# A change to a kernel

A Trainium2 kernel in Tile. Each change is traced through the code before it is run; then its result is given, and at the end why.

## The inputs

From the reference program:

~~~python
D_MODEL = 1024
BATCH = 1
SEQ = 512
DEPTH = 1
CHUNK = 64
HEAD_DIM = 64
N_HEADS_SB = 4
N_HEADS_CH = 8
CONV_CH = 256
CONV_WIDTH = 3
N_PREV_CHUNKS = 8
BAND = (N_PREV_CHUNKS + 1) * CHUNK
REL_CLIP = 128
Q_BLOCK = 128
D_SB = N_HEADS_SB * HEAD_DIM
D_CH = N_HEADS_CH * HEAD_DIM
D_MIX = D_SB + D_CH + CONV_CH
D_IN = 3 * D_SB + 3 * D_CH + 3 * CONV_CH
N_OUT_GROUPS = D_MIX // HEAD_DIM
D_FF = ((8 * D_MODEL // 3 + 255) // 256) * 256
EPS = 1e-6
CONV_CH_2 = D_MODEL
CONV_WIDTH_2 = 31
N_Q_HEADS = 16
N_KV_HEADS = 2
GROUP = N_Q_HEADS // N_KV_HEADS
ATTN_W = N_Q_HEADS * HEAD_DIM
KV_W = N_KV_HEADS * HEAD_DIM
WINDOW = 128
BLOCK = 128
ROPE_THETA = 10000.0
PEER_HEADS = 8
N_KEYS = 128
N_EXPERTS = N_KEYS * N_KEYS
PEER_DKEY = 256
PEER_DHALF = PEER_DKEY // 2
PEER_TOPK = 16
PEER_CHUNK = 128
IN_COLS = 2 * CONV_CH_2 + ATTN_W + 2 * KV_W + 2 * D_MODEL
NEG = -1e30
_drawn_inputs = setup_inputs
def setup_inputs(seed=0):
    out = dict(first_inputs(seed))
    for name, value in second_inputs(seed + 1).items():
        if name != "x":
            out[name + "_2"] = value
    return out
def setup_inputs(seed=0):
    import zlib
    import numpy as np
    out = dict(_drawn_inputs(seed))
    spreads = {}
    factors = {'q_norm_w': 4.404,
     'k_norm_w': 5.506,
     'out_norm_w': 3.567,
     'ffn_norm_w': 4.873,
     'norm1_g_2': 8.0,
     'b_in_2': 8.0,
     'conv_b_2': 64.0,
     'conv_ln_g_2': 64.0,
     'conv_ln_b_2': 64.0,
     'attn_sinks_2': 200.0,
     'norm2_g_2': 64.0,
     'final_g_2': 23.037}
    for name, (base, spread) in spreads.items():
        noise = np.random.default_rng([zlib.crc32(name.encode()), seed]).standard_normal(out[name].shape)
        drawn = base * np.exp(spread * noise) if base else spread * noise
        out[name] = __import__('jax').numpy.asarray(drawn.astype(out[name].dtype))
    for name, factor in factors.items():
        out[name] = (out[name] * factor).astype(out[name].dtype)
    return out
~~~

## The kernel

This version passes the check below. Parts that the changes do not touch are left out, as marked.

~~~python
import math
from itertools import chain
from contextlib import ExitStack
import numpy as np
import concourse.bass as bass
import concourse.tile as tile
from concourse import mybir
F32 = mybir.dt.float32
F32R = mybir.dt.float32r
BF16 = mybir.dt.bfloat16
I32 = mybir.dt.int32
U32 = mybir.dt.uint32
AF = mybir.ActivationFunctionType
ALU = mybir.AluOpType
AX = mybir.AxisListType
PSUM = bass.MemoryType.PSUM
DRAM = bass.MemoryType.DRAM
P = 128
T = 512
D = 1024
KT = 8
NB = 4
EPS = 1e-6
NEG = -1e30
NFF = 22
NOCT = 16
TBB = 5
TUNE = dict(l1=5, sb=2, l2=5, z1=3.5, zk=0.0, w1=3.0, s1=6.0, sk=0.003, p1=3.0, stag=1.0, s2=4.0, p2=2.8, r1=2.5, r2=5.0,
            o2=3.0, cv=1.0, cg=1.7, g=3.0, gy=6.0)
SEQ1 = "v012a3gggggg"
GSP = (2, 4, 6, 8)
CVG = (1, 3, 5)
PRE1 = ((0, 3, 4, 1, 2), (6, 5), (7,))
TC = 16
NTC = T // TC
NRES = 2
VORD = list(range(NOCT - 1, NOCT - 1 - NRES, -1)) + list(range(NOCT - NRES))
PAR = {}
_n = 0
for _name, _w in (("attn_norm", 8), ("out_norm", 8), ("ffn_norm", 8), ("qn", 1), ("kn", 1), ("cw1", 6),
                  ("norm1", 8), ("b_in", 42), ("cw2", 248), ("cb2", 8), ("ln_g", 8), ("ln_b", 8),
                  ("norm2", 8), ("final", 8), ("inv", 1), ("sinks", 16), ("bv", 128), ("rbc", 8)):
    PAR[_name] = (_n, _w)
    _n += _w
NPAR = _n
U_GLU = 24 + 8 + 66
NU_BASE = U_GLU + 42 + 24 + 16
class Merge:
    def __init__(self, **width):
        self.t = 0.0
        self.width = width
        self.active = []
        self.queue = {k: [] for k in width}
    def spawn(self, lane, gen):
        self.queue[lane].append(gen)
        self.fill(lane)
    def fill(self, lane):
        while self.queue[lane] and sum(e[2] == lane for e in self.active) < self.width[lane]:
            self.active.append([self.t, self.queue[lane].pop(0), lane])
    def side(self, lanes=None):
        s = min((e for e in self.active if lanes is None or e[2] in lanes), key=lambda e: e[0])
        self.t = max(self.t, s[0])
        try:
            cost, gap = next(s[1])
        except StopIteration:
            self.active.remove(s)
            self.fill(s[2])
            return
        self.t += cost
        s[0] = self.t + gap
    def drain(self, lanes):
        while any(e[2] in lanes for e in self.active):
            self.side()
    def run(self, gen):
        out = []
        def top():
            out.append((yield from gen))
        for cost in top():
            if isinstance(cost, tuple):
                self.drain(cost)
                continue
            if callable(cost):
                while not cost():
                    self.side()
                continue
            self.t += cost
            while self.active and min(e[0] for e in self.active) <= self.t:
                self.side()
        return out[0]
def body(tc, a, upto=None, auto=False):
    nc = tc.nc
    V, S, G, PE = nc.vector, nc.scalar, nc.gpsimd, nc.tensor
    with ExitStack() as ctx:
        if not auto:
            ctx.enter_context(tc.manual_schedule())
        def mkpool(stack, name, **k):
            return stack.enter_context(tc.tile_pool(name=name, bufs=1, **k))
        cst = mkpool(ctx, "cst")
        wp = mkpool(ctx, "wp")
        hx = mkpool(ctx, "hx")
        ap = mkpool(ctx, "ap")
        def slot(name, dt=F32):
            return ap.tile([P, KT, T], dt, tag="slot", name=name, bufs=2)
        dr = mkpool(ctx, "dr", space=DRAM)
        preload = lambda i: nc.scalar.preload_act_table_set(i)
        xT = cst.tile([P, KT, T], F32, name="xT")
        x_in = a["x_t"].rearrange("p (k t) -> p k t", k=KT)
        par = cst.tile([P, NPAR], F32, name="par")
        nc.scalar.dma_start(par, a["par"])
        nc.sync.dma_start(xT[:, 0:2], x_in[:, 0:2])
        def pc(name, i=0, n=1):
            c = PAR[name][0] + i
            return par[:, c:c + n]
        ones = cst.tile([P, P], F32, name="ones")
        V.memset(ones, 1.0)
        nones = cst.tile([P, P], F32, name="nones")
        V.memset(nones, -1.0)
        half = cst.tile([P, 64], F32, name="half")
        V.memset(half, -0.5)
        ident = cst.tile([P, P], F32, name="ident")
        G.affine_select(ident, ones, pattern=[[1, P]], base=0, channel_multiplier=-1,
                        compare_op=ALU.is_equal, fill=0.0)
        ntri = cst.tile([P, P], F32, name="ntri")
        G.affine_select(ntri, nones, pattern=[[-1, P]], base=0, channel_multiplier=1,
                        compare_op=ALU.is_ge, fill=0.0)
        AHEAD = 2
        NU = NU_BASE + 256
# ... lines 128 to 130 left out
        def src(i):
            if i < NU_BASE:
                return a["w"], i // 2
            i -= NU_BASE
            return (a["u"], i // 2) if i < 128 else (a["v"], (i - 128) // 2)
        def feed(upto_unit):
            upto_unit = min(upto_unit, NU)
            while st["split"] < upto_unit:
                i = st["split"]
                while st["dma"] < min(i + 3, NU):
                    j = st["dma"]
                    t, n = src(j)
                    raws[j // 2] = wp.tile([P, 2, D], F32, tag="raw", name=f"raw{j}", bufs=2)
                    pr_ = t[n].rearrange("p (u c) -> p u c", u=2)
                    if j == 0:
                        for e in range(2):
                            nc.sync.dma_start(raws[0][:, e], pr_[:, e])
                            nc.sync.dma_start(xT[:, 2 + 3 * e:5 + 3 * e], x_in[:, 2 + 3 * e:5 + 3 * e])
                    else:
                        nc.sync.dma_start(raws[j // 2], pr_)
                    st["dma"] += 2
                r = raws[i // 2][:, i % 2, :]
                hi = wp.tile([P, D], F32R, tag="whi", name=f"w{i}h", bufs=3)
                lo = wp.tile([P, D], F32R, tag="wlo", name=f"w{i}l", bufs=3)
# ... lines 155 to 158 left out
        def unit(ahead=AHEAD):
            i = st["use"]
            feed(i + 1 + ahead)
            st["use"] += 1
            return parts.pop(i)
        prod_n = [0]
        cur = [None]
        def prod():
            if prod_n[0] % 8 == 0:
                cur[0] = unit()
            c = (prod_n[0] % 8) * P
            prod_n[0] += 1
            return cur[0][0][:, c:c + P], cur[0][1][:, c:c + P]
        def mm3(out, lh, ll, rh, rl, first, last):
            PE.matmul(out, lh, rl, start=first, stop=False)
            PE.matmul(out, ll, rh, start=False, stop=False)
            PE.matmul(out, lh, rh, start=False, stop=last)
        pps = ExitStack()
        ctx.enter_context(pps)
        psm = mkpool(pps, "psm", space=PSUM)
        ph = ExitStack()
        ctx.enter_context(ph)
        wk = mkpool(ph, "wk")
        NT2 = 48
        def t2(name, dt=F32):
            return wk.tile([P, T], dt, tag="t2", name=name, bufs=NT2)
        def pmm(name):
            return psm.tile([P, T], F32, tag="ps", name=name, bufs=8)
        psd = pmm
        def linear(hs, name):
            o = pmm(name)
            n = len(hs)
            for k in range(n):
                lh, ll = prod()
                mm3(o, lh, ll, hs[k][0], hs[k][1], k == 0, k == n - 1)
                yield 0.65
            return o
        def split(src, name, scale=None, lo_eng=V):
            h, l = t2(name + "h", F32R), t2(name + "l", F32R)
            if scale is None:
                S.activation(h, src, AF.Copy)
                lo_eng.tensor_tensor(l, src, h.bitcast(F32), ALU.subtract)
            else:
                S.activation(h, src, AF.Copy, scale=scale)
                lo_eng.scalar_tensor_tensor(l, src, scale, h.bitcast(F32), ALU.mult, ALU.subtract)
            return h, l
        def sumsq(acc, xk, k, name, E=V):
            if k == 0:
                acc = hx.tile([P, T], F32, tag="acc", name=name + "acc")
                S.activation(acc, xk, AF.Square)
            else:
                sq = t2(f"{name}sq{k}")
                S.activation(sq, xk, AF.Square)
                E.tensor_tensor(acc, acc, sq, ALU.add)
            return acc
        def rms_steps(acc, name, out, gap=0.0):
            yield 0, gap
            s_ = psd(name + "st")
            for b in range(NB):
                PE.matmul(s_[:, b:b + 1], acc[:, b * P:(b + 1) * P], ones[:, 0:1], start=True, stop=True)
            v = hx.tile([P, 2, NB], F32, tag="r4", name=name + "v", bufs=2)
            V.tensor_scalar(v[:, 0], s_[:, :NB], 1.0 / D, EPS, ALU.mult, ALU.add)
            G.tensor_tensor(v[:, 1], v[:, 0], half[:, :NB], ALU.pow)
            yield 0.3, 1.6
            rb = psd(name + "rb")
            for b in range(NB):
                PE.transpose(rb[:, b * P:(b + 1) * P], v[:, 1, b:b + 1].to_broadcast([P, P]), ident)
            r = hx.tile([P, T], F32, tag="rt", name=name + "r", bufs=1)
            S.activation(r, rb, AF.Copy)
            out[:] = [v[:, 1], r]
            yield 0.9, 0.6
        def norm_in(k, wname, nxt):
            if k == 0:
                cur_n[:] = [slot(wname + "h", F32R), slot(wname + "l", F32R)]
            h, l = cur_n[0][:, k], cur_n[1][:, k]
            S.activation(h, xT[:, k, :], AF.Copy, scale=pc(wname, k))
            V.scalar_tensor_tensor(l, xT[:, k, :], pc(wname, k), h.bitcast(F32), ALU.mult, ALU.subtract)
            nxt.append((h, l))
        cur_n = []
        preload("natural_log_exp_and_others")
        tn = TUNE
        mg = Merge(at=tn["l1"], sb=tn["sb"], ln=1, cv=1, cg=1, ls=1, oh=1)
        run = mg.run
        y_tok = [t2(f"y{k}").rearrange("p (b d) -> p b d", b=NB) for k in range(KT)]
        ys = [None] * KT
        def group_norm(g):
            yg = y_tok[g // 2][:, :, (g % 2) * 64:(g % 2) * 64 + 64]
            sq = wk.tile([P, NB, 64], F32, tag="gsq", name=f"gsq{g}", bufs=1)
            S.activation(sq, yg, AF.Square)
            s_ = wk.tile([P, 3, NB], F32, tag="gst", name=f"gst{g}", bufs=4)
            V.tensor_reduce(s_[:, 0], sq, axis=AX.X, op=ALU.add)
            V.tensor_scalar(s_[:, 1], s_[:, 0], 1.0 / 64, EPS, ALU.mult, ALU.add)
            G.tensor_tensor(s_[:, 2], s_[:, 1], half[:, :NB], ALU.pow)
            V.tensor_tensor(yg, yg, s_[:, 2][:, :, None].to_broadcast([P, NB, 64]), ALU.mult)
        def y_transpose(k):
            pt = psd(f"yT{k}")
            for b in range(NB):
                PE.transpose(pt[:, b * P:(b + 1) * P], y_tok[k][:, b, :], ident)
            ys[k] = split(pt, f"ys{k}", scale=pc("out_norm", k))
        Q = {}
        def sb_head(h):
            q, k = Q[f"qa{h // 2}"], Q[f"ka{h // 2}"]
            rows = slice((h % 2) * 64, (h % 2) * 64 + 64)
            wts = {}
            carry = None
            for kb in (3, 2, 1, 0):
                c0 = kb * P
                n = T - c0
                z = psd(f"z{h}{kb}")
                zz = z[:, c0:]
                PE.matmul(zz, k[rows, c0:c0 + P], q[rows, c0:], start=True, stop=True)
                ab = t2(f"ab{h}{kb}")
                S.activation(ab[:, c0:], zz, AF.Abs)
                S.activation(ab[:, c0:], ab[:, c0:], AF.Exp, scale=-1.0)
                S.activation(ab[:, c0:], ab[:, c0:], AF.Ln, bias=1.0)
                sp = t2(f"sp{h}{kb}")
                V.scalar_tensor_tensor(sp[:, c0:], zz, 0.0, ab[:, c0:], ALU.max, ALU.add)
                G.affine_select(sp[:, c0:c0 + P], sp[:, c0:c0 + P], pattern=[[1, P]], base=0,
                                channel_multiplier=-1, compare_op=ALU.is_gt, fill=0.0)
                yield n * 0.00167, tn["z1"] + n * tn["zk"]
                PE.matmul(zz, ntri, sp[:, c0:], start=False, stop=True, skip_group_check=True)
                if carry is not None:
                    PE.matmul(z[:, c0 + P:], nones, carry[:, c0 + P:], start=False, stop=True,
                              skip_group_check=True)
                w = t2(f"w{h}{kb}")
                S.activation(w[:, c0:], zz, AF.Exp)
# ... lines 285 to 287 left out
                if kb:
                    if carry is not None:
                        V.tensor_tensor(sp[:, c0 + P:], sp[:, c0 + P:], carry[:, c0 + P:], ALU.add)
                    carry = sp
                yield n * 0.003, tn["w1"]
            yield 0, 1.0
            o = psd(f"osb{h}")
# ... lines 295 to 306 left out
        def load_tb(h):
            if h < 8:
                tbs[h] = wk.tile([P, 256], F32, tag="tb", name=f"tb{h}", bufs=TBB)
                nc.sync.dma_start(tbs[h], a["tb"][h])
                G.memset(tbs[h][0:64, 192:256], NEG)
        def ch_head(h):
            q, k = qb_t[h // 2], kb_t[h // 2]
            rows = slice((h % 2) * 64, (h % 2) * 64 + 64)
            yield 0, tn["stag"] * (h % 2)
            tb = tbs.pop(h)
            sm = wk.tile([P, 2, NB], F32, tag="sm", name=f"sm{h}", bufs=5)
            for qb in range(NB):
# ... lines 319 to 328 left out
                m = wk.tile([P, 1], F32, tag="m", name=f"m{h}{qb}", bufs=8)
                V.tensor_reduce(m, s[:, :nk], axis=AX.X, op=ALU.max, negate=True)
                S.activation(s[:, :nk], s[:, :nk], AF.Exp, bias=m, accum_out=sm[:, 0, qb:qb + 1])
                yield nk * 0.00167, tn["s1"] + nk * tn["sk"]
                pt = psd(f"pt{h}{qb}")
                for kb in range(qb + 1):
                    PE.transpose(pt[:, kb * P:(kb + 1) * P], s[:, kb * P:(kb + 1) * P], ident)
                pT = t2(f"pT{h}{qb}")
                if qb % 2:
                    S.activation(pT[:, :nk], pt[:, :nk], AF.Copy)
                else:
                    V.tensor_copy(pT[:, :nk], pt[:, :nk])
                yield nk * 0.00167, tn["p1"]
                o = psd(f"och{h}{qb}")
                for kb in range(qb + 1):
# ... lines 344 to 351 left out
            if h % 2:
                yield 0, tn["gy"]
                y_transpose(2 + h // 2)
                yield 0.9, 0
        def conv_side(c, ac):
            yield 0, 6.0
            pt = psd(f"cvt{c}")
            for b in range(NB):
                PE.transpose(pt[:, b * P:(b + 1) * P], ac[:, b * P:(b + 1) * P], ident)
            V.tensor_copy(y_tok[6 + c], pt.rearrange("p (b d) -> p b d", b=NB))
            group_norm(12 + 2 * c)
            group_norm(13 + 2 * c)
            yield 0.9, tn["gy"]
            y_transpose(6 + c)
            yield 0.9, 0
# ... lines 367 to 371 left out
        rr = []
        mg.spawn("ln", rms_steps(acc, "n1", rr, 4.0))
        va = [t2(f"va{i}").rearrange("p (b c) -> p b c", b=2) for i in range(2)]
        qb_t, kb_t, vb = [], [], []
        qkr = wk.tile([P, 2, 8, NB], F32, name="qkr")
        qkw = cst.tile([P, 1], F32, name="qkw")
        V.tensor_tensor(qkw, pc("qn"), pc("kn"), ALU.mult)
        bsel = wk.tile([P, 2], F32, name="bsel")
# ... lines 380 to 395 left out
        def qk_stat(s, i, sq):
# ... lines 397 to 400 left out
            tmp = wk.tile([P, NB, 2], F32, tag="qkv", name=f"qkv{s}{i}", bufs=2)
# ... lines 402 to 416 left out
        def qk_pair(i, sqs):
            yield from qk_stat(0, i, sqs[0])
            yield from qk_stat(1, i, sqs[1])
            for h in (2 * i, 2 * i + 1):
                mg.spawn("at", ch_head(h))
        def block1():
# ... lines 423 to 425 left out
            for x in SEQ1:
                if x == "a":
                    for i, n in enumerate(("qa0", "qa1", "ka0", "ka1")):
                        o = yield from linear(hs, n)
                        if first:
                            yield ("ln",)
                            first = False
                        Q[n] = t2(n)
                        V.scalar_tensor_tensor(Q[n], o, 0.125 if i < 2 else 1.0, rr[1], ALU.mult, ALU.mult)
                    for b, o in enumerate((yield from v_proj(256, "va", hs))):
                        S.activation(va[b // 2][:, b % 2, :], o[:, :256], AF.Copy, scale=rr[0][:, b:b + 1])
                    for h in range(4):
                        mg.spawn("sb", sb_head(h))
                elif x == "v":
                    for b, o in enumerate((yield from v_proj(512, "vb", hs))):
                        if first:
                            yield ("ln",)
                            first = False
                        t = t2(f"vb{b}")
                        S.activation(t, o, AF.Copy, scale=rr[0][:, b:b + 1])
                        vb.append(t)
                elif x in "0123":
# ... lines 448 to 452 left out
                    for s in range(2):
                        o = yield from linear(hs, f"qkb{s}{i}")
                        if first:
                            yield ("ln",)
                            first = False
                        t = t2(f"qk{s}{i}")
# ... lines 459 to 464 left out
                        sqs.append(sq)
                    mg.spawn("ln", qk_pair(i, sqs))
                else:
                    i = len(gs)
                    o = yield from linear(hs, f"g{i}")
# ... lines 470 to 484 left out
                    V.tensor_tensor(ac, ac, gs[c], ALU.mult)
                    mg.spawn("cv", conv_side(c, ac))
            gs.clear()
            npre = 3
            us = [unit(0) for _ in range(npre)]
            pre = [pmm(f"wo{m}") for m in range(npre)]
            for ks in PRE1:
                for k in ks:
                    if ks is PRE1[-1]:
                        yield ("at", "sb", "ln", "cv")
                    yield lambda k=k: ys[k] is not None
                for m in range(npre):
                    for k in ks:
                        c = slice(k * P, (k + 1) * P)
                        mm3(pre[m], us[m][0][:, c], us[m][1][:, c], ys[k][0], ys[k][1], k == PRE1[0][0], k == PRE1[-1][-1])
                        yield 0.65
            us = hs = None
            feed(st["use"] + 2)
            acc = yield from residual(ys, "wo", "ffn_norm", fs, pre)
            ys[:] = [None] * KT
            return acc
        def residual(hs, name, wname, nxt, pre=()):
            acc = None
            for m in range(KT):
                o = pre[m] if m < len(pre) else (yield from linear(hs, f"{name}{m}"))
                V.tensor_tensor(xT[:, m, :], xT[:, m, :], o, ALU.add)
                norm_in(m, wname, nxt)
                acc = sumsq(acc, xT[:, m, :], m, name)
            return acc
        def dump(ts):
            for k in range(KT):
                nc.sync.dma_start(a["dbg"].rearrange("p (k t) -> p k t", k=KT)[:, k], ts[k])
        fs = []
        acc = run(block1())
        if upto == "x1":
            return dump([xT[:, k] for k in range(KT)])
        mg.spawn("ln", rms_steps(acc, "n2", rr, 2.0))
        hid, ns = [], []
        def ffn():
            for i in range(NFF):
                og = yield from linear(fs, f"gate{i}")
                if i == 0:
                    yield ("ln",)
                ou = yield from linear(fs, f"up{i}")
                g_, u_ = t2(f"sg{i}"), t2(f"su{i}")
# ... lines 530 to 533 left out
                hid.append(split(g_, f"hid{i}", lo_eng=G))
            fs.clear()
            return (yield from residual(hid, "down", "norm1", ns))
        cos_t = wk.tile([P, T], F32, name="cos_t")
        sin_t = wk.tile([P, T], F32, name="sin_t")
        hpi = wk.tile([P, 1], F32, name="hpi")
        V.memset(hpi, math.pi / 2)
        def rope_tables():
            pi_ = wk.tile([P, T], I32, tag="t2", name="posi", bufs=NT2)
# ... lines 543 to 548 left out
            c1 = 6.28125
            c2 = float(np.float32(np.floor((2 * math.pi - c1) * 2.0 ** 21) / 2.0 ** 21))
            c3 = float(np.float32(2 * math.pi - c1 - c2))
            for c in (c1, c2, c3):
                V.scalar_tensor_tensor(ang, kf, -c, ang, ALU.mult, ALU.add)
# ... lines 554 to 557 left out
            yield 0, 0
        preload("silu_and_others")
        mg.spawn("at", rope_tables())
        acc = run(ffn())
        hid.clear()
        if upto == "x2":
            return dump([xT[:, k] for k in range(KT)])
        perm = wk.tile([P, P], F32, name="perm")
        V.memset(perm, 0.0)
        for g in range(2):
            c = 64 * g
            V.tensor_scalar(perm[:, c:c + 32], ident[:, c + 32:c + 64], -1.0, None, ALU.mult)
            V.tensor_copy(perm[:, c + 32:c + 64], ident[:, c:c + 32])
        identb = wk.tile([P, P], BF16, name="identb")
        V.tensor_copy(identb, ident)
        band = wk.tile([P, 2, 4 * P], BF16, name="band")
        zb = wk.tile([P, P], BF16, name="zb")
        V.memset(zb, 0.0)
        for c in range(8):
            blk = band[:, c // 4, (c % 4) * P:(c % 4 + 1) * P]
            if c == 0:
                V.memset(blk, NEG)
            elif c % 2 == 0:
                G.affine_select(blk, zb, pattern=[[1, P]], base=0, channel_multiplier=-1,
                                compare_op=ALU.is_gt, fill=NEG)
            else:
                G.affine_select(blk, zb, pattern=[[-1, P]], base=0, channel_multiplier=1,
                                compare_op=ALU.is_ge, fill=NEG)
        nsk = wk.tile([P, 16], F32, name="nsk")
        V.tensor_scalar(nsk, pc("sinks", 0, 16), -1.0, None, ALU.mult)
        onesd = wk.tile([P, P], F32, name="onesd")
        V.memset(onesd, 1.0 / D)
        mg.spawn("ln", rms_steps(acc, "n3", rr, 2.0))
        cys, s1 = [None] * KT, {}
        def conv31(i, u):
            E, e = (G, "g") if i in CVG else (V, "v")
            acc = t2(f"cy{i}")
            w = lambda j: pc("cw2", i * 31 + j)
            E.tensor_scalar(acc, u, w(30), pc("cb2", i), ALU.mult, ALU.add)
            for s in range(1, 31):
                if E is V:
                    V.scalar_tensor_tensor(acc[:, s:], u[:, :T - s], w(30 - s), acc[:, s:], ALU.mult, ALU.add)
                    yield 0, tn["cv"]
                else:
                    t = t2(f"cvt{i}{s}")
                    S.activation(t[:, s:], u[:, :T - s], AF.Copy, scale=w(30 - s))
                    G.tensor_tensor(acc[:, s:], acc[:, s:], t[:, s:], ALU.add)
                    yield 0, tn["cg"]
            cys[i] = acc
            if e in s1:
                E.tensor_tensor(s1[e], s1[e], acc, ALU.add)
            else:
                s1[e] = t2("s1" + e)
                E.tensor_copy(s1[e], acc)
            yield 0, 0.6
        cs = []
        def layer_norm():
            V.tensor_tensor(s1["v"], s1["v"], s1["g"], ALU.add)
            yield 0, 8.0
            mup = psd("mu")
            PE.matmul(mup, onesd, s1["v"], start=True, stop=True)
            mu = s1["g"]
            S.activation(mu, mup, AF.Copy)
            yield 0.9, 0.5
            acc = None
            for i in range(KT):
                (V, G)[i % 2].tensor_tensor(cys[i], cys[i], mu, ALU.subtract)
                acc = sumsq(acc, cys[i], i, "ln")
                yield 0, 0.8
            lr = []
            yield from rms_steps(acc, "ln", lr, 6.0)
            for i in range(KT):
                V.scalar_tensor_tensor(cys[i], cys[i], pc("ln_g", i), lr[1], ALU.mult, ALU.mult)
                S.activation(cys[i], cys[i], AF.Silu, bias=pc("ln_b", i))
                cs.append(split(cys[i], f"cs{i}", lo_eng=(V, G)[i % 2]))
                yield 0, 1.2
            s1.clear()
            cys.clear()
        kt2, v2, q2 = [], [], [None] * KT
        def rope(t, name, put):
            yield 0, tn["r1"]
            rot = psd(name + "rot")
            PE.matmul(rot, perm, t, start=True, stop=True)
            t_ = t2(name + "r")
            G.tensor_tensor(t_, t, cos_t, ALU.mult)
            V.tensor_tensor(t, rot, sin_t, ALU.mult)
            G.tensor_tensor(t_, t_, t, ALU.add)
            put(t_)
            yield 0.9, tn["r2"]
        os_ = [None] * KT
        def swa(i):
            q, k = q2[i], kt2[0]
            oq = t2(f"oq{i}")
            for n, (pr, e) in enumerate(((0, 0), (0, 1), (1, 0), (1, 1))):
                rows = slice(e * 64, e * 64 + 64)
                head = 2 * i + e
                sc = psd(f"w{i}{n}")
                sv = sc.rearrange("p (b k) -> p b k", b=2)
                PE.matmul(sc, identb, band[:, pr], start=True, stop=False, skip_group_check=True)
                for b in range(2):
                    qb = 2 * pr + b
                    k0 = max(qb - 1, 0) * P
                    PE.matmul(sv[:, b, (P if qb == 0 else 0):], q[rows, qb * P:(qb + 1) * P],
                              k[rows, k0:(qb + 1) * P], start=False, stop=True, skip_group_check=True)
                m = wk.tile([P, 6, 2], F32, tag="m2", name=f"m2{i}{n}", bufs=8)
                sink = nsk[:, head:head + 1].to_broadcast([P, 2])
                V.tensor_reduce(m[:, 0], sv, axis=AX.X, op=ALU.max, negate=True)
                V.scalar_tensor_tensor(m[:, 1], m[:, 0], 0.125, sink, ALU.mult, ALU.min)
                V.tensor_tensor(m[:, 2], m[:, 1], sink, ALU.subtract)
                S.activation(m[:, 3], m[:, 2], AF.Exp)
                s = t2(f"p{i}{n}")
                for b in range(2):
                    S.activation(s[:, b * 256:b * 256 + 256], sv[:, b], AF.Exp, scale=0.125, bias=m[:, 1, b:b + 1],
                                 accum_out=m[:, 4, b:b + 1])
                V.tensor_tensor(m[:, 5], m[:, 3], m[:, 4], ALU.add)
                V.reciprocal(m[:, 5], m[:, 5])
                yield 1.1, tn["s2"]
                pt = psd(f"pt2{i}{n}")
                c0 = P if pr == 0 else 0
                for c in range(c0 // P, 4):
                    PE.transpose(pt[:, c * P:(c + 1) * P], s[:, c * P:(c + 1) * P], ident)
                pT = t2(f"pT2{i}{n}")
                if e:
                    S.activation(pT[:, c0:], pt[:, c0:], AF.Copy)
                else:
                    V.tensor_copy(pT[:, c0:], pt[:, c0:])
                yield 0.86, tn["p2"]
                o = psd(f"o2{i}{n}")
                for b in range(2):
                    qb = 2 * pr + b
# ... lines 688 to 690 left out
                                  v2[qb - 1 + c][:, e * 64:(e + 1) * 64], start=c == cs_[0], stop=c == 1)
                V.tensor_tensor(oq.rearrange("p (b e d) -> p b e d", b=NB, e=2)[:, 2 * pr:2 * pr + 2, e],
                                o[:, :P].rearrange("p (b d) -> p b d", b=2),
                                m[:, 5][:, :, None].to_broadcast([P, 2, 64]), ALU.mult)
                yield 0.86, 0.3
            yield 0, tn["o2"]
            pt = psd(f"oT{i}")
            for b in range(NB):
                PE.transpose(pt[:, b * P:(b + 1) * P], oq[:, b * P:(b + 1) * P], ident)
            os_[i] = split(pt, f"os{i}")
            q2[i] = None
            yield 0.9, 0
        def block2():
            mg.width["at"] = tn["l2"]
            o = yield from linear(ns, "k2")
            yield ("ln",)
            kr = t2("kr")
            V.tensor_tensor(kr, o, rr[1], ALU.mult)
            S.activation(kr, kr, AF.Identity, bias=pc("b_in", 24))
            mg.spawn("at", rope(kr, "k2", kt2.append))
            vt = t2("v2")
            for b, o in enumerate((yield from v_proj(128, "v2", ns))):
                V.scalar_tensor_tensor(vt[:, b * P:(b + 1) * P], o[:, :P], rr[0][:, b:b + 1], pc("bv", 0, P),
                                       ALU.mult, ALU.add)
                v2.append(vt[:, b * P:(b + 1) * P])
            gates_ = []
            def some(upto_):
                while len(gates_) < upto_:
                    i = len(gates_)
                    n, base = (("ga", 34), ("gc", 26))[i // 8]
                    o = yield from linear(ns, f"{n}{i % 8}")
                    t = t2(f"{n}{i % 8}")
                    V.tensor_tensor(t, o, rr[1], ALU.mult)
                    gates_.append((t, base + i % 8))
            for i2 in range(0, KT, 2):
                for i in (i2, i2 + 1):
                    o = yield from linear(ns, f"q2{i}")
                    t = t2(f"qr{i}")
                    V.tensor_tensor(t, o, rr[1], ALU.mult)
                    S.activation(t, t, AF.Identity, bias=pc("b_in", 16 + i))
                    def put(r, i=i):
                        q2[i] = r
                    mg.spawn("at", chain(rope(t, f"q2{i}", put), swa(i)))
                us = []
                for i in (i2, i2 + 1):
                    ov = yield from linear(ns, f"val{i}")
                    u = t2(f"u{i}")
                    V.tensor_tensor(u, ov, rr[1], ALU.mult)
                    og = yield from linear(ns, f"gl{i}")
                    sg = t2(f"sgl{i}")
                    V.tensor_tensor(sg, og, rr[1], ALU.mult)
                    us.append((u, sg))
                for i in (i2, i2 + 1):
                    u, sg = us[i - i2]
                    S.activation(sg, sg, AF.Sigmoid, bias=pc("b_in", 8 + i))
                    V.scalar_tensor_tensor(u, u, pc("b_in", i), sg, ALU.add, ALU.mult)
                    mg.spawn("cg" if i in CVG else "cv", conv31(i, u))
                yield from some(GSP[i2 // 2])
            yield from some(16)
            ns.clear()
            yield ("cv", "cg", "at")
            for t, c in gates_[:KT]:
                S.activation(t, t, AF.Sigmoid, bias=pc("b_in", c))
            ga, gc = [g[0] for g in gates_[:KT]], [g[0] for g in gates_[KT:]]
            mg.spawn("ln", layer_norm())
            for i in range(KT):
                o = yield from linear(os_, f"ao{i}")
                V.tensor_tensor(ga[i], ga[i], o, ALU.mult)
            os_.clear()
            yield ("ln",)
            for t, c in gates_[KT:]:
                S.activation(t, t, AF.Sigmoid, bias=pc("b_in", c))
            gates_.clear()
            ms = []
            for i in range(KT):
                oc = yield from linear(cs, f"co{i}")
                t = gc[i]
                V.tensor_tensor(t, t, oc, ALU.mult)
                V.tensor_tensor(t, t, ga[i], ALU.add)
                ga[i] = gc[i] = None
                ms.append(split(t, f"ms{i}"))
            cs.clear()
            return (yield from residual(ms, "wo2", "norm2", hp))
        hp = []
        acc = run(block2())
        if upto == "x3":
            return dump([xT[:, k] for k in range(KT)])
        cos_t = sin_t = None
        ph.close()
        ph = ExitStack()
        h2p = ExitStack()
        h2pool = mkpool(h2p, "h2p", side="right")
        wk = mkpool(ph, "wk2")
        NT2 = 8
        h2 = []
        def norm2():
            h2h = h2pool.tile([P, KT, T], F32R, name="h2h")
            h2l = h2pool.tile([P, KT, T], F32R, name="h2l")
            for k in range(KT):
                t = t2(f"h2n{k}")
                S.activation(t, xT[:, k, :], AF.Copy, scale=pc("norm2", k))
                G.tensor_tensor(t, t, rr[1], ALU.mult)
                S.activation(h2h[:, k], t, AF.Copy)
                G.tensor_tensor(h2l[:, k], t, h2h[:, k].bitcast(F32), ALU.subtract)
                h2.append((h2h[:, k], h2l[:, k]))
                yield 0, 4.0
        iota = wk.tile([P, P], F32, name="iota")
        G.iota(iota, pattern=[[1, P]], base=0, channel_multiplier=0, allow_small_or_imprecise_dtypes=True)
        stop_ = [wk.tile([P, 2, NB, 16], F32, name=f"stop{h}") for h in range(8)]
        itop_ = [wk.tile([P, 2, NB, 16], F32, name=f"itop{h}") for h in range(8)]
        iu = wk.tile([P, NB, 16], U32, name="iu")
        IJG = wk.tile([P, NB, 3, P], F32, name="IJG")
        def top16(vals, idx, x, n):
            V.max(vals[:, 0:8], x)
            V.max_index(idx[:, 0:8], vals[:, 0:8], x)
            V.match_replace(x, vals[:, 0:8], x, -3.0e38)
            V.max(vals[:, 8:16], x)
            V.max_index(idx[:, 8:16], vals[:, 8:16], x)
        def head_lists(h, qs):
            so, io = stop_[h], itop_[h]
            sk = wk.tile([P, 2, P], F32, tag="sk", name=f"skeys{h}", bufs=2)
            nc.sync.dma_start(sk, a["sk"].rearrange("p (l n) -> p l n", l=16)[:, 2 * h:2 * h + 2])
            yield 0, 3.0
            for c in range(2):
                s_ = psd(f"sk{h}{c}")
                for b in range(NB):
                    PE.matmul(s_[:, b * P:(b + 1) * P], qs[c][:, b * P:(b + 1) * P], sk[:, c, :],
                              start=True, stop=True)
                sc = t2(f"skc{h}{c}")
# ... lines 820 to 825 left out
        def head_best(h):
            so, io = stop_[h], itop_[h]
            best = wk.tile([P, 3, NB, 16], F32, tag="best", name=f"best{h}", bufs=2)
            pos = wk.tile([P, 2, NB, 16], U32, tag="pos", name=f"pos{h}", bufs=2)
# ... lines 830 to 836 left out
            ab = wk.tile([P, 2, NB, 16], F32, tag="pab", name=f"pab{h}", bufs=2)
# ... lines 838 to 856 left out
        g_dr = dr.tile([NOCT, P, NTC, 8, TC], F32, name="g_dr")
        a_dr = [dr.tile([P, 8, T], F32, name=f"a_dr{o}") for o in range(NOCT - NRES)]
        def gates():
            for b in range(NB):
# ... lines 861 to 864 left out
                ij = wk.tile([P, 3, P], F32, tag="ij", name=f"ij{b}", bufs=2)
                S.activation(ij, pt[:, :3 * P].rearrange("p (c t) -> p c t", c=3), AF.Copy)
                yield 0.7, 1.0
                def hots(t0):
                    v4 = lambda o: o.rearrange("p (t n) -> p t n", t=4)
                    o0, o1 = t2(f"oi{b}{t0}", F32R), t2(f"oj{b}{t0}")
                    V.tensor_tensor(v4(o0), iota[:, None, :].to_broadcast([P, 4, P]),
                                    ij[:, 0, t0:t0 + 4][:, :, None].to_broadcast([P, 4, P]), ALU.is_equal)
                    for t in range(4):
                        V.tensor_scalar(o1[:, t * P:(t + 1) * P], iota, ij[:, 1, t0 + t:t0 + t + 1],
                                        ij[:, 2, t0 + t:t0 + t + 1], ALU.is_equal, ALU.mult)
                    hl = wk.tile([P, 4, 2, P], F32R, tag="hl", name=f"hl{b}{t0}", bufs=3)
                    S.activation(hl[:, :, 0], v4(o1), AF.Copy)
                    return o0, v4(o1), hl
                def lows(o0, o1, hl):
                    V.tensor_tensor(hl[:, :, 1], o1, hl[:, :, 0].bitcast(F32), ALU.subtract)
# ... lines 881 to 883 left out
                for t0 in range(0, P, 4):
# ... lines 885 to 895 left out
                    if t0 % TC == 0:
                        stage = wk.tile([P, P, TC], F32, tag="stage", name=f"stage{b}{t0}", bufs=2)
# ... lines 898 to 902 left out
                    if t0 % TC == TC - 4:
                        n = (b * P + t0) // TC
                        nc.gpsimd.dma_start(g_dr[:, :, n].rearrange("o i j t -> i o j t"),
                                            stage.rearrange("p (o j) t -> p o j t", o=NOCT))
                    yield 0.43, tn["g"]
            yield 0, 0
        aocts = {}
        def peer_u():
            mg.spawn("ln", rms_steps(acc, "n4", rr, 2.0))
            for h in range(8):
                qs = []
                for c in range(2):
                    o = yield from linear(hp, f"pq{h}{c}")
                    if h + c == 0:
                        yield ("ln",)
                        mg.spawn("ln", norm2())
                    t = t2(f"pqs{h}{c}")
                    V.tensor_tensor(t, o, rr[1], ALU.mult)
                    qs.append(t)
                mg.spawn("ls", head_lists(h, qs))
            yield ("ln",)
            hp.clear()
            cur_n.clear()
            for h in range(8):
                mg.spawn("ls", head_best(h))
            mg.spawn("ls", gates())
            for o in range(NOCT):
# ... lines 930 to 936 left out
                if o < NOCT - NRES:
                    nc.scalar.dma_start(a_dr[o], ao)
                else:
                    aocts[o] = ao
        octs = {}
        def last_phase():
            nonlocal wk, ph, NT2
            ph.close()
            ph = ExitStack()
            ctx.enter_context(ph)
            wk = mkpool(ph, "wk3")
            NT2 = 12
            fetch_g(0)
        def fetch_g(n):
            if n < NOCT:
                go = wk.tile([P, NTC, 8, TC], F32, tag="goct", name=f"goct{n}", bufs=2)
                nc.sync.dma_start(go, g_dr[VORD[n]])
                octs[n] = go
        def fetch_a(n):
            if n < NOCT and VORD[n] not in aocts:
                aocts[VORD[n]] = slot(f"aocv{n}")
                nc.sync.dma_start(aocts[VORD[n]], a_dr[VORD[n]])
        run(peer_u())
        h2.clear()
        h2p.close()
        pps.close()
        psm = mkpool(ctx, "psm3", space=PSUM)
        psd = pmm = lambda name: psm.tile([P, T], F32, tag="acc", name=name, bufs=8)
        acc8 = [psm.tile([P, T], F32, tag="acc", name=f"acc{m}", bufs=8) for m in range(KT)]
        def weighted(n, j):
            ao, go = aocts[VORD[n]], octs[n]
            w = t2(f"wv{n}{j}")
            V.tensor_tensor(w.rearrange("p (c t) -> p c t", c=NTC),
                            ao[:, j].rearrange("p (c t) -> p c t", c=NTC), go[:, :, j, :], ALU.mult)
            return split(w, f"wv{n}{j}") + unit()
        def mix(m, q, first, last):
            wh, wl, vh, vl = q
            c = slice(m * P, (m + 1) * P)
            mm3(acc8[m], vh[:, c], vl[:, c], wh, wl, first, last)
        NLAST = 3
        for n in range(NOCT):
            fetch_g(n + 1)
            fetch_a(n + 1)
            for j in range(8 if n < NOCT - 1 else 8 - NLAST):
                q = weighted(n, j)
                for m in range(KT):
# ... lines 983 to 985 left out
        qs = [weighted(NOCT - 1, j) for j in range(8 - NLAST, 8)]
        sq = None
        for m in range(KT):
            for i, q in enumerate(qs):
                mix(m, q, False, i == NLAST - 1)
            V.tensor_tensor(xT[:, m, :], xT[:, m, :], acc8[m], ALU.add)
            sq = sumsq(sq, xT[:, m, :], m, "fin")
            S.activation(xT[:, m, :], xT[:, m, :], AF.Copy, scale=pc("final", m))
        acc8 = None
        for _ in rms_steps(sq, "fin", rr):
            pass
        out = a["out"].rearrange("p (k t) -> p k t", k=KT)
        for m in range(KT):
            (G if m % 3 == 2 else V).tensor_tensor(xT[:, m, :], xT[:, m, :], rr[1], ALU.mult)
            (nc.sync, nc.scalar)[m % 2].dma_start(out[:, m], xT[:, m, :])
def units_of(w):
    K, M = w.shape
    return list(w.reshape(K // P, P, M // P, P).transpose(2, 0, 1, 3).reshape(-1, 8, P, P)
                .transpose(0, 2, 1, 3).reshape(-1, P, 1024))
def units_nat(w):
    K, M = w.shape
    per = 1024 // M
    return list(w.reshape(K // (P * per), per, P, M).transpose(0, 2, 1, 3).reshape(-1, P, 1024))
def pair(us):
    return np.stack(us).reshape(-1, 2, P, 1024).transpose(0, 2, 1, 3).reshape(-1, P, 2048)
def col(v):
    return np.asarray(v).reshape(-1, P).T
def layout(inp):
    f = {k: np.asarray(v) for k, v in inp.items()}
    w1 = f["w_in"][0]
    us = []
    qb, kb, gb = units_of(w1[:, 768:1280]), units_of(w1[:, 1280:1792]), units_of(w1[:, 2304:3072])
    for x in SEQ1:
        if x == "a":
            us += units_of(w1[:, 0:512]) + units_nat(w1[:, 512:768])
        elif x == "v":
            us += units_nat(w1[:, 1792:2304])
        elif x == "g":
            us.append(gb.pop(0))
        else:
            us += [qb[int(x)], kb[int(x)]]
    us += units_of(f["w_out"][0])
    ga, up = units_of(f["w_gate"][0]), units_of(f["w_up"][0])
    for g, u in zip(ga, up):
        us += [g, u]
    us += units_of(f["w_down"][0])
    hperm = np.stack([np.arange(8), 8 + np.arange(8)], 1).reshape(-1)
    fperm = (hperm[:, None] * 64 + np.arange(64)).reshape(-1)
    w2, b2 = f["w_in_2"][0], f["b_in_2"][0]
    val, gate = units_of(w2[:, :1024]), units_of(w2[:, 1024:2048])
    us += units_of(w2[:, 3072:3200])
    us += units_nat(w2[:, 3200:3328])
    uq = units_of(w2[:, 2048:3072][:, fperm])
    gg = units_of(w2[:, 4352:5376]) + units_of(w2[:, 3328:4352])
    done = 0
    for i in range(0, 8, 2):
        us += [uq[i], uq[i + 1], val[i], gate[i], val[i + 1], gate[i + 1]] + gg[done:GSP[i // 2]]
        done = GSP[i // 2]
    us += gg[done:]
    us += units_of(f["w_attn_o_2"][0][fperm])
    us += units_of(f["w_conv_out_2"][0])
    us += units_of(f["w_out_2"][0])
    us += units_of(f["w_peer_q_2"][0])
    assert len(us) == NU_BASE
    par = np.zeros((P, NPAR), np.float32)
    def put(name, v):
        c, n = PAR[name]
        assert v.shape == (P, n), (name, v.shape)
        par[:, c:c + n] = v
    put("attn_norm", col(f["attn_norm_w"][0]))
    put("out_norm", col(f["out_norm_w"][0]))
    put("ffn_norm", col(f["ffn_norm_w"][0]))
    put("qn", np.tile(f["q_norm_w"][0], 2)[:, None])
    put("kn", np.tile(f["k_norm_w"][0], 2)[:, None])
    put("cw1", f["conv_w"][0].reshape(3, 2, P).transpose(2, 0, 1).reshape(P, 6))
    rb = f["rel_bias"][0]
    put("rbc", np.broadcast_to(rb[:, 256], (P, 8)))
    idx = np.minimum(256 + np.arange(P)[:, None] - np.arange(256)[None, :], 256)
    put("norm1", col(f["norm1_g_2"][0]))
    bq = b2[2048:3072][fperm]
    put("b_in", col(np.concatenate([b2[:2048], bq, b2[3072:]])))
    put("cw2", f["conv_w_2"][0].reshape(31, 8, P).transpose(2, 1, 0).reshape(P, 248))
    put("cb2", col(f["conv_b_2"][0]))
    put("ln_g", col(f["conv_ln_g_2"][0]))
    put("ln_b", col(f["conv_ln_b_2"][0]))
    put("norm2", col(f["norm2_g_2"][0]))
    put("final", col(f["final_g_2"]))
    inv = (10000.0 ** (-(np.arange(32) / 32))).astype(np.float32)
    put("inv", np.tile(inv, 4)[:, None])
    put("sinks", np.broadcast_to(f["attn_sinks_2"][0][hperm], (P, 16)))
    put("bv", np.broadcast_to(b2[3200:3328], (P, 128)))
    u = f["peer_u_2"][0].reshape(P, P, KT, P).transpose(1, 3, 2, 0).reshape(64, 2, P, 1024)
    v = f["peer_v_2"][0].reshape(P, P, D).transpose(1, 0, 2).reshape(NOCT, 8, P, 1024)
    v = v[VORD].reshape(64, 2, P, 1024)
    return dict(
        x_t=f["x"][0].T.reshape(KT, P, T).transpose(1, 0, 2).reshape(P, KT * T),
        w=pair(us), par=par, tb=rb[:, idx],
        u=u.transpose(0, 2, 1, 3).reshape(64, P, 2048), v=v.transpose(0, 2, 1, 3).reshape(64, P, 2048),
        sk=f["peer_sub_keys_2"][0].reshape(16, P, P).transpose(2, 0, 1).reshape(P, 2048),
        pos=f["positions_2"].reshape(1, T),
    )
def kernel(**inputs):
    import concourse.bacc as bacc
    from concourse.bass_utils import run_bass_kernel_spmd
    nc = bacc.Bacc("TRN2", target_bir_lowering=False, num_devices=1)
    arrays, aps = {}, {}
    for name, v in layout(inputs).items():
        v = np.ascontiguousarray(v)
        arrays[f"in_{name}"] = v
        aps[name] = nc.dram_tensor(f"in_{name}", v.shape, mybir.dt.from_np(v.dtype), kind="ExternalInput").ap()
    aps["out"] = nc.dram_tensor("out_t", (P, KT * T), F32, kind="ExternalOutput").ap()
    with tile.TileContext(nc) as tc:
        body(tc, aps)
    r = run_bass_kernel_spmd(nc, [arrays], core_ids=[0])
    got = r.results[0]["out_t"]
    return got.reshape(P, KT, T).transpose(2, 1, 0).reshape(1, T, D)
~~~

## The check

Each version is built for the chip and then run in the instruction-level simulator with its race detector on. The run must end, and the outputs must be finite and agree with the reference within bounds. A version can fail by a data race, a semaphore race, a deadlock, NaN or inf, wrong values, a read of memory that it has not written, or a refusal by the build. The simulator fills memory that was never written with NaN and refuses most reads of bytes that still belong to an earlier tile. Tile gives a tile its slot at its first write; tiles of one tag take their slots in the order in which the code first writes them, while other ready work may be reordered; a deadlock over slots is found when the kernel is built.

## Change 1, to the kernel above

~~~diff
--- before.py
+++ after.py
@@ -26,7 +26,7 @@
 NOCT = 16
 TBB = 5
 TUNE = dict(l1=5, sb=2, l2=5, z1=3.5, zk=0.0, w1=3.0, s1=6.0, sk=0.003, p1=3.0, stag=1.0, s2=4.0, p2=2.8, r1=2.5, r2=5.0,
-            o2=3.0, cv=1.0, cg=1.7, g=3.0, gy=6.0)
+            o2=3.0, np=4, ln=8.0, cv=1.0, cg=1.7, g=3.0, gy=6.0)
 SEQ1 = "v012a3gggggg"
 GSP = (2, 4, 6, 8)
 CVG = (1, 3, 5)
@@ -223,7 +223,7 @@
             rb = psd(name + "rb")
             for b in range(NB):
                 PE.transpose(rb[:, b * P:(b + 1) * P], v[:, 1, b:b + 1].to_broadcast([P, P]), ident)
-            r = hx.tile([P, T], F32, tag="rt", name=name + "r", bufs=1)
+            r = t2("lnr") if name == "ln" else hx.tile([P, T], F32, tag="rt", name=name + "r", bufs=1)
             S.activation(r, rb, AF.Copy)
             out[:] = [v[:, 1], r]
             yield 0.9, 0.6
@@ -613,7 +613,7 @@
         cs = []
         def layer_norm():
             V.tensor_tensor(s1["v"], s1["v"], s1["g"], ALU.add)
-            yield 0, 8.0
+            yield 0, tn["ln"]
             mup = psd("mu")
             PE.matmul(mup, onesd, s1["v"], start=True, stop=True)
             mu = s1["g"]
@@ -746,18 +746,20 @@
                     V.scalar_tensor_tensor(u, u, pc("b_in", i), sg, ALU.add, ALU.mult)
                     mg.spawn("cg" if i in CVG else "cv", conv31(i, u))
                 yield from some(GSP[i2 // 2])
-            yield from some(16)
-            ns.clear()
+            yield from some(16 - tn["np"])
             yield ("cv", "cg", "at")
             for t, c in gates_[:KT]:
                 S.activation(t, t, AF.Sigmoid, bias=pc("b_in", c))
-            ga, gc = [g[0] for g in gates_[:KT]], [g[0] for g in gates_[KT:]]
+            ga = [g[0] for g in gates_[:KT]]
             mg.spawn("ln", layer_norm())
             for i in range(KT):
                 o = yield from linear(os_, f"ao{i}")
                 V.tensor_tensor(ga[i], ga[i], o, ALU.mult)
             os_.clear()
+            yield from some(16)
+            ns.clear()
             yield ("ln",)
+            gc = [g[0] for g in gates_[KT:]]
             for t, c in gates_[KT:]:
                 S.activation(t, t, AF.Sigmoid, bias=pc("b_in", c))
             gates_.clear()
@@ -1041,8 +1043,10 @@
     for i in range(0, 8, 2):
         us += [uq[i], uq[i + 1], val[i], gate[i], val[i + 1], gate[i + 1]] + gg[done:GSP[i // 2]]
         done = GSP[i // 2]
-    us += gg[done:]
+    npost = TUNE["np"]
+    us += gg[done:16 - npost]
     us += units_of(f["w_attn_o_2"][0][fperm])
+    us += gg[16 - npost:]
     us += units_of(f["w_conv_out_2"][0])
     us += units_of(f["w_out_2"][0])
     us += units_of(f["w_peer_q_2"][0])
~~~

### Trace

1. The diff, in order.
 - `TUNE` gains `np=4` and `ln=8.0`. These are host numbers.
 - `rms_steps`: for the name "ln", `r` comes from `t2("lnr")` (tag "t2", 48 slots of [P,T] F32) in place of tag "rt" (1 slot in `hx`).
 - `layer_norm`: its first gap becomes `tn["ln"]`, still 8.0.
 - `block2`: `some(16)` becomes `some(12)`; the last four gc projections move after the `ao` loop; `ns.clear()` and `gc` move with them.
 - `layout`: the weight units `gg[12:16]` move behind the attention-output units.

2. Weight order. The stream is positional, so is every linear still fed its own unit? `GSP` ends at 8, so after the last pair `done` = 8 and `gates_` holds 8. The kernel then takes `some(12)`: i = 8..11, gc0..gc3. It next takes ao0..ao7, `some(16)` with i = 12..15 (gc4..gc7), and co0..co7. The layout gives `gg[8:12]`, eight units of w_attn_o, `gg[12:16]`, eight units of w_conv_out. The orders agree. Each of these linears calls `prod` eight times, which is one unit, so the `% 8` alignment holds. The total is unchanged, so `assert len(us) == NU_BASE` holds, and so does the pairing by two.

3. Gate lists and biases. `ga = [g[0] for g in gates_[:KT]]` needs only the eight ga entries, present since the last `GSP`. `gc = [g[0] for g in gates_[KT:]]` is now built after `some(16)`, so it has eight. In `some`, i = 12 gives `(("ga", 34), ("gc", 26))[1]` and column 26 + 4, as before. The first sigmoid loop covers only the ga gates; the second covers all of gc, after the late projections have written them. Built before the late projections, the list would have had only four entries; the moved line avoids that.

4. Does `rr[1]` still hold the n3 factor when gc4..gc7 are scaled? Block 2 reads `V.tensor_tensor(t, o, rr[1], ALU.mult)` after `layer_norm` is spawned. The side fills its own list: `rms_steps(acc, "ln", lr, 6.0)`, so the Python entry `rr[1]` is unchanged. The memory is the real issue: tag "rt" has `bufs=1`, so a second "rt" tile could not be written while the n3 tile had later readers. The first hunk closes this: "ln" now writes `lnr` in another pool, and "rt" is next written by "n4", spawned in `peer_u` after `block2` ends.

5. The other `hx` tags under "ln". "r4" has two slots, n3 and ln. n3's `rr[0]` is read last in the v2 loop, and `lr` needs only its row `r`. "acc" has one slot: the n3 accumulator was read by the n3 matmuls, and block 2 passed `yield ("ln",)` after them. The late linears add no reader to either.

6. `ns` lifetime. Its eight h/l pairs live in the two "slot" tiles of `ap`. The next `slot` call is `norm_in(0, "norm2", ...)` inside the `wo2` residual, after all the co linears. The late linears read `ns` before that, and `ns.clear()` now follows them, so no slot is taken early.

7. The 48 "t2" slots, counted by last access. `hid` alone has 44 tiles and the eight `y_tok` tiles are never cleared, so holding by name would not fit the passing code. At the start of the layer norm: 12 gates, 16 `os_`, 8 `cys`, 2 `s1`, at most two squares: 40, where the old text had 44.

8. The tight point is the end of the layer norm. With steps of 0.65, `ao` takes 64 × 0.65 = 41.6 plus 2.1 of side costs. The side spends about 9.4 to mu, eight trips of about 1.3, about 10 in the rms, and eight more trips of about 1.3, so its last split falls near the end of `ao`. Taking all `os_` as still live: 12 + 16 + 14 finished `cs` + `cys[7]` + `lnr` + 2 new = 46. The four postponed gates pay for `lnr`. A middle trip, i = 4, gives 12 + 16 + 8 + 4 + 1 + 2 = 43.

9. After `ao`, `os_` has been read for the last time, and gc4..gc7 add four: 12 + 4 + 16 `cs` + `lnr` + at most one `cys` is 34. Ms pairs come later, as `gc` and `ga` fall away. No slot cycle shows here.

10. Does the earlier drain raise the count before the layer norm? `yield ("cv", "cg", "at")` now runs with 12 gates instead of 16. The conv and attention sides allocate the same tiles in the same relative style, with four fewer gates beside them. Lines of `swa` are partly left out, but they do not change. The drain still waits for all `cys` and `os_` entries before `layer_norm` and `ao` read them.

11. PSUM. The late linears take `pmm` tiles of tag "ps", eight single banks, while `layer_norm` may take mup, st and rb one after another. Each is evacuated soon: `V.tensor_tensor(t, o, rr[1], ...)` for a gate, `S.activation(r, rb, AF.Copy)` for rb. Each tile has its own bank, and the Trainium skill's accumulation rule is met because each linear starts with `start=True` in its own bank.

12. Operands of `lnr`. ScalarE writes SBUF F32 [P,T] from PSUM, and VectorE reads it with `cys[i]` and `pc("ln_g", i)` in `scalar_tensor_tensor`, with all tiles starting at partition 0. At that call `t2` is the first `wk`, still open. The name "lnr" is not used elsewhere in printed code; "n4" and "fin" take the other branch.

13. Weighing. The riskiest access is the late read of `rr[1]` beside the layer norm; the line `r = t2("lnr") if name == "ln" else ...` keeps "rt" intact. The second is the t2 budget, at most 46 of 48 and lower than before. Kernel and layout orders match, so values should be unchanged. The forecast is a pass.

Verdict before the run: it passes the check (chance of passing: 92 in 100).

### Result

The version passed the check.

## Why change 1 passed

A near version deadlocked:

~~~text
DeadlockException: Deadlock detected!
Tile lnr_7805 (needed by I-7806, InstActivation from kernel.py::227) is waiting for a slot of tag 'rt' of pool 'hx' (bufs=1); all of that tag's slots are held by n3r_4874.
Tile raw148_7931 (needed by I-7932, InstDMACopy from kernel.py::150) is waiting for a slot of tag 'raw' of pool 'wp' (bufs=2); all of that tag's slots are held by raw144_7744, raw146_7833.
If the tiles on a line above must be live at the same time, raise bufs= for their tag or give some of them another tag.
  line 1101, in kernel: with tile.TileContext(nc) as tc:
~~~

From that version to this one:

~~~diff
--- before.py
+++ after.py
@@ -224,5 +224,5 @@
             for b in range(NB):
                 PE.transpose(rb[:, b * P:(b + 1) * P], v[:, 1, b:b + 1].to_broadcast([P, P]), ident)
-            r = hx.tile([P, T], F32, tag="rt", name=name + "r", bufs=1)
+            r = t2("lnr") if name == "ln" else hx.tile([P, T], F32, tag="rt", name=name + "r", bufs=1)
             S.activation(r, rb, AF.Copy)
             out[:] = [v[:, 1], r]
~~~

The change moves the last four gate projections, gc4 to gc7, behind the `ao` loop. They still scale with `V.tensor_tensor(t, o, rr[1], ALU.mult)`, where `rr[1]` is the n3 row, while `layer_norm`, which still runs beside `ao`, writes a row of its own before them.

Tag "rt" in `hx` has one slot. What keeps it right is `r = t2("lnr") if name == "ln" else ...`: the layer-norm row goes to a "t2" slot, so n3's row stays until gc7 has read it.

The near version differs only in that line. Its message names the pair: `lnr_7805`, needed by the activation I-7806, waits for 'rt', held by `n3r_4874`. The n3 row can be released only after the gc4 to gc7 reads, which are written after that activation.

The second message line fits. Counting weight units, `ao` uses 136 to 143, gc4 to gc7 use 144 to 147, co0 uses 148; so raw144 and raw146 are the late gates' weights. Likely their splits stand behind I-7806 on its engine; those lines of `feed` are left out.

The deciding rule, one slot held until its tile's last reader, is shown by the code's `bufs=1` and the message. No program came from the near version, so nothing of it reaches a chip.

The trace in hindsight. The forecast was right. Step 4 decided it: it asked whether n3's row survives the layer norm, saw that a second "rt" tile could not be written while n3 had later readers, and named the change that closes it, whose line step 13 quotes. The near version's message confirms exactly that pair. One slip stands in step 4: it calls the closing change the first hunk, but the diff's first hunk edits `TUNE` and the `lnr` line is in the second.

The counts recompute: 40 in step 7, 46 and 43 in step 8, 34 in step 9, and 41.6 plus 2.1 for the `ao` span. Step 8 bounds the 48 slots by a timing estimate and takes all `os_` as live, so it is a model; the pass settles that no "t2" slot cycle arises. Step 10 rests on left-out lines of `swa`, unchanged by the diff. Step 2's weight order is settled by the pass as well.

To carry over. When projections are moved past a phase that writes a tile of the same single-slot tag as a factor they still read, check that tag's `bufs` against the last moved reader, and count the slots of the tag that takes the new tile.
